# A change to a kernel

A Trainium2 kernel in Tile. Each change is traced through the code before it is run; then its result is given, and at the end why.

## The inputs

From the reference program:

~~~python
D_MODEL = 1024
BATCH = 1
SEQ = 512
DEPTH = 2
DEC_BATCH = 8
DEC_SEQ = 4
PAST_LEN = 1024
PAGE_SIZE = 128
WINDOW = 128
SWA_BLOCK = WINDOW
HD_A = 64
HQ_A = 8
HKV_A = 2
G_A = HQ_A // HKV_A
H_B = 4
DK_B = 64
DV_B = 128
GATE_RANK = 16
GATE_TAU = 16.0
GLA_CHUNK = 64
CONV_W = 3
D_FF = ((8 * D_MODEL // 3 + 127) // 128) * 128
N_EVEN = (DEPTH + 1) // 2
N_ODD = DEPTH // 2
EPS = 1e-6
SPLIT_EVEN = (HQ_A * HD_A, HKV_A * HD_A, HKV_A * HD_A, H_B * DK_B, H_B * DK_B, H_B * DV_B, H_B * DV_B, GATE_RANK)
D_IN_EVEN = sum(SPLIT_EVEN)
D_MIX_EVEN = HQ_A * HD_A + H_B * DV_B
kernel_name = "hybrid_swa_gla_shortconv_convffn_step"
_drawn_inputs = setup_inputs
def setup_inputs(seed: int = 0) -> dict:
    key = jax.random.key(seed)
    ks = jax.random.split(key, 24)
    f32 = jnp.float32
    D = D_MODEL
    F2 = 2 * D_FF
    def nrm(k, shape, scale):
        return jax.random.normal(k, shape, f32) * scale
    return {
        "x_prompt": nrm(ks[0], (BATCH, SEQ, D), 1.0),
        "x_sample": nrm(ks[1], (DEC_BATCH, DEC_SEQ, D), 1.0),
        "cache_swa_k": nrm(ks[2], (N_EVEN, DEC_BATCH, WINDOW, HKV_A, HD_A), 1.0),
        "cache_swa_v": nrm(ks[3], (N_EVEN, DEC_BATCH, WINDOW, HKV_A, HD_A), 1.0),
        "state_gla": nrm(ks[4], (N_EVEN, DEC_BATCH, H_B, DK_B, DV_B), 0.5),
        "state_conv": nrm(ks[5], (N_ODD, DEC_BATCH, CONV_W - 1, D), 1.0),
        "state_ffn": nrm(ks[6], (DEPTH, DEC_BATCH, CONV_W - 1, F2), 1.0),
        "norm_mix_pre": 1.0 + nrm(ks[7], (DEPTH, D), 0.05),
        "norm_mix_post": 1.0 + nrm(ks[8], (DEPTH, D), 0.05),
        "norm_ffn_pre": 1.0 + nrm(ks[9], (DEPTH, D), 0.05),
        "norm_ffn_post": 1.0 + nrm(ks[10], (DEPTH, D), 0.05),
        "w_in_even": nrm(ks[11], (N_EVEN, D, D_IN_EVEN), D ** -0.5),
        "w_gate_up": nrm(ks[12], (N_EVEN, GATE_RANK, H_B * DK_B), GATE_RANK ** -0.5),
        "b_gate": nrm(ks[13], (N_EVEN, H_B * DK_B), 0.1),
        "attn_sinks": nrm(ks[14], (N_EVEN, HQ_A), 0.5),
        "gla_norm": 1.0 + nrm(ks[15], (N_EVEN, H_B * DV_B), 0.05),
        "w_out_even": nrm(ks[16], (N_EVEN, D_MIX_EVEN, D), D_MIX_EVEN ** -0.5),
        "w_in_odd": nrm(ks[17], (N_ODD, D, 3 * D), D ** -0.5),
        "conv_w_odd": nrm(ks[18], (N_ODD, CONV_W, D), CONV_W ** -0.5),
        "w_out_odd": nrm(ks[19], (N_ODD, D, D), D ** -0.5),
        "ffn_up": nrm(ks[20], (DEPTH, D, F2), D ** -0.5),
        "ffn_conv_w": nrm(ks[21], (DEPTH, CONV_W, F2), CONV_W ** -0.5),
        "ffn_conv_b": nrm(ks[22], (DEPTH, F2), 0.02),
        "ffn_down": nrm(ks[23], (DEPTH, D_FF, D), D_FF ** -0.5),
    }
def setup_inputs(seed=0):
    import zlib
    import numpy as np
    out = dict(_drawn_inputs(seed))
    spreads = {}
    factors = {}
    for name, (base, spread) in spreads.items():
        noise = np.random.default_rng([zlib.crc32(name.encode()), seed]).standard_normal(out[name].shape)
        drawn = base * np.exp(spread * noise) if base else spread * noise
        out[name] = __import__('jax').numpy.asarray(drawn.astype(out[name].dtype))
    for name, factor in factors.items():
        out[name] = (out[name] * factor).astype(out[name].dtype)
    return out
~~~

## The kernel

This version passes the check below. Parts that the changes do not touch are left out, as marked.

~~~python
from contextlib import ExitStack
import numpy as np
import concourse.bacc as _bacc
import concourse.bass as bass
import concourse.tile as tile
from concourse import mybir
from concourse._compat import with_exitstack
from concourse.bass_utils import run_bass_kernel_spmd as _run
from concourse.masks import make_identity
F32 = mybir.dt.float32
F32R = mybir.dt.float32r
U32 = mybir.dt.uint32
AF = mybir.ActivationFunctionType
ALU = mybir.AluOpType
AX = mybir.AxisListType
P = 128
D = 1024
NC = D // P
TP = 512
NB, NT = 8, 4
TS = NB * NT
T = TP + TS
HALF = ((0, 256), (256, 288))
W = 128
HD = 64
F = 2816
FC = F // P
C2 = 2 * FC
PARTS = (4, 4, 4, 4, 2, 4)
RAW, PLAIN = 5, 6
UN = 4 * P
MID = T // 2
GLV = (64, 32, 16, 8, 4, 2, 1)
EPS = 1e-6
NEG = -1e30
AW = 568
SLOPES = [2.0 ** (-(i + 1)) for i in range(8)]
QA, KA, VA, QB, KB, VB, RB, GLR = 0, 512, 640, 768, 1024, 1280, 1792, 2304
def _constants():
    qi = np.arange(P)[:, None]
    sj = np.arange(2 * P)[None, :]
    dist = P + qi - sj
    ok = (dist >= 0) & (dist <= W)
    ndist = np.where(ok, -dist, 2.0 * NEG).astype(np.float32)
    rows = np.arange(P)
    n4, h, t = rows // 32, (rows // 4) % 8, rows % 4
    sl = np.array(SLOPES)[h]
    dbias = np.full((P, 2, P + TS), NEG, np.float32)
    for g in range(2):
        n = 4 * g + n4
        dc = W + t[:, None] - np.arange(P)[None, :]
        dbias[:, g, :P] = np.where(dc <= W, -sl[:, None] * dc, NEG)
        m = np.arange(TS)[None, :]
        dn = t[:, None] - (m % 4)
        dbias[:, g, P:] = np.where((m // 4 == n[:, None]) & (dn >= 0), -sl[:, None] * dn, NEG)
    hsel = (h[:, None] == np.arange(8)[None, :]).astype(np.float32)
    nsl = np.broadcast_to(-np.array(SLOPES)[None, :], (P, 8))
    j = np.arange(P)[:, None]
    i = np.arange(P)[None, :]
    tri = [(j <= i) / 16.0, (j > i) / 16.0]
    masks = []
    for hh in GLV:
        masks.append((j // (2 * hh) == i // (2 * hh)) & (j % (2 * hh) < hh) & (i % (2 * hh) >= hh))
    masks.append(j == i)
    blk = j // 4 == i // 4
    strii = [blk & (j <= i), blk & (j > i)]
    cat = np.concatenate(tri + masks, axis=1).astype(np.float32)
    small = np.concatenate([s[:, :32] / 16.0 for s in strii] + [(j // 4 == np.arange(8)[None, :])], axis=1)
    return (
        np.concatenate([ndist, dbias.reshape(P, -1), hsel, nsl], axis=1).astype(np.float32),
        np.concatenate([cat, small], axis=1).astype(np.float32),
    )
CA_N = 256 + 2 * (P + TS) + 16
CB_N = 10 * P + 32 * 2 + 8
@with_exitstack
def tile_hybrid_step(
    ctx,
    tc,
    x_prompt,
    x_sample,
    cache_k,
    cache_v,
    state_gla,
    state_conv,
    state_ffn,
    norm_mix_pre,
    norm_mix_post,
    norm_ffn_pre,
    norm_ffn_post,
    w_in_even,
    w_gate_up,
    b_gate,
    attn_sinks,
    gla_norm,
    w_out_even,
    w_in_odd,
    conv_w_odd,
    w_out_odd,
    ffn_up,
    ffn_conv_w,
    ffn_conv_b,
    ffn_down,
    const_a,
    const_b,
    y_prompt,
    y_sample,
    swa_k_p,
    swa_v_p,
    gla_p,
    conv_p,
    ffn_p,
    swa_k_s,
    swa_v_s,
    gla_s,
    conv_s,
    ffn_s,
):
    nc = tc.nc
    V, S, G, PE = nc.vector, nc.scalar, nc.gpsimd, nc.tensor
    cpool = ctx.enter_context(tc.tile_pool(name="cpool", bufs=1))
    apool = ctx.enter_context(tc.tile_pool(name="apool", bufs=48))
    wpool = ctx.enter_context(tc.tile_pool(name="wpool", bufs=10))
    kpool = ctx.enter_context(tc.tile_pool(name="kpool", bufs=2))
    hpool = ctx.enter_context(tc.tile_pool(name="hpool", bufs=6))
    vpool = ctx.enter_context(tc.tile_pool(name="vpool", bufs=8))
    pg = ctx.enter_context(tc.tile_pool(name="pg", bufs=5, space=bass.MemoryType.PSUM))
    px = ctx.enter_context(tc.tile_pool(name="px", bufs=3, space=bass.MemoryType.PSUM))
    uid = [0]
    def nm(s):
        uid[0] += 1
        return f"{s}{uid[0]}"
    def at(dt=F32, w=T, s="a"):
        return apool.tile([P, w], dt, tag="a", name=nm(s))
    def tt(w=T, s="t"):
        return apool.tile([P, w], F32, tag="t", name=nm(s), bufs=10)
    def sm_(w=256, s="m"):
        return hpool.tile([P, w], F32, tag="h", name=nm(s))
    def pst(s="ps"):
        return px.tile([P, 512], F32, tag="px", name=nm(s))
    def ht():
        return hpool.tile([P, 288], F32, tag="h", name=nm("h"))
    def vt_(n, s="v"):
        return vpool.tile([P, n], F32, tag="v", name=nm(s))
    def bc_mid(ap2, n):
        return ap2.unsqueeze(1).to_broadcast([ap2.shape[0], n, ap2.shape[1]])
    ident = cpool.tile([P, P], F32, tag="ident", name="ident")
    make_identity(nc, ident)
    ones = cpool.tile([P, 1], F32, tag="ones", name="ones")
    V.memset(ones, 1.0)
    warm = cpool.tile([P, 1], F32, tag="warm", name="warm")
    S.activation(warm, ones, AF.Square)
    mhalf = cpool.tile([P, 8], F32, tag="mhalf", name="mhalf")
    V.memset(mhalf, -0.5)
    def transpose(out, in_):
        k = in_.shape[0]
        PE.transpose(out, in_, ident[:k, :k])
    units = []
    wready = []
    hold = []
    vhold = []
    def raw_tile():
        return wpool.tile([P, UN], F32, tag="wr", name=nm("wr"), bufs=11)
    def prepare(upto, eng=V):
        while len(wready) <= min(upto, len(units) - 1):
            load = units[len(wready)]
            src = load()
            wl = wpool.tile([P, UN], F32R, tag="wl", name=nm("wl"))
            wh = wpool.tile([P, UN], F32R, tag="wh", name=nm("wh"))
            ins = S.activation(wh, src, AF.Copy)
            in_turn("hi", ins)
            if hold:
                behind(ins, hold[0])
            ins = eng.tensor_tensor(wl, src, wh.bitcast(F32), ALU.subtract)
            in_turn("lo" if eng is V else "lo_g", ins)
            if vhold and eng is V:
                behind(ins, vhold[0])
            if load in packed_units:
                wk, lk = (t.rearrange("p (k c) -> p k c", k=4) for t in (wh, wl))
                eng.tensor_copy(wk[:, :, 16:32], lk[:, :, 0:16])
            wready.append((wh, wl))
    packed_units = []
    turn = {}
    def in_turn(what, ins):
        if what in turn:
            behind(ins, turn[what])
        turn[what] = ins
    def unit(w, r0, c0, nkb=4):
        def load():
            wr = raw_tile()
            ins = nc.sync.dma_start(
                wr.rearrange("p (k c) -> p k c", k=nkb),
                w[r0 : r0 + nkb * P, c0 : c0 + UN // nkb].rearrange("(k p) c -> p k c", p=P),
            )
            in_turn("load", ins)
            return wr
        return load
    def cols(w, c0):
        return [unit(w, r0, c0) for r0 in (0, 4 * P)]
    def down(w, r0, nkb):
        if nkb == 8:
            return [u for m in range(NC) for u in cols(w, m * P)]
        step = 4 // nkb
        return [unit(w, r0, m * P, nkb) for m in range(0, NC, step)]
    def quads(w, c1, c2):
        t = {}
        def load(k, r0, c0):
            t[k] = unit(w, r0, c0)()
        def more(k, src):
            in_turn("sum", G.dma_start(t[k], src, accum_op=ALU.add))
        def rows(k, r0, c0):
            src = w[r0 : r0 + 4 * P, c0 : c0 + P].rearrange("(k p) c -> p k c", p=P)
            in_turn("sum", G.dma_start(t[k].rearrange("p (k c) -> p k c", k=4), src, accum_op=ALU.add))
        def first():
            load("a", 0, c1)
            load("s1", 0, c2)
            rows("s1", 4 * P, c2)
            load("s2", 0, c1)
            more("s2", t["s1"])
            load("b", 4 * P, c1)
            load("s3", 0, c1)
            rows("s3", 0, c2)
            load("s4", 4 * P, c1)
            more("s4", t["s2"])
            load("d", 4 * P, c2)
            return t["a"]
        return [first] + [lambda k=k: t[k] for k in ("s2", "s1", "b", "s3", "s4", "d")]
    nxt = [0]
    def mm3(ps, w, i, xh, xl, kb, n, sl, first, last, packed=False):
        wh, wl = w
        wh, wl = wh[:, i * P : i * P + P], wl[:, i * P : i * P + P]
        ins = PE.matmul(ps[:, :n], lhsT=wh, rhs=xh[kb][:, sl], start=first, stop=False, skip_group_check=True)
        for f in fences:
            f[0] -= 3 * n / 2400.0
            if f[0] < 0.0:
                behind(ins, f[1])
        PE.matmul(ps[:, :n], lhsT=wh, rhs=xl[kb][:, sl], start=False, stop=last and packed, skip_group_check=True)
        if not packed:
            PE.matmul(ps[:, :n], lhsT=wl, rhs=xh[kb][:, sl], start=False, stop=last, skip_group_check=True)
    fences = []
    def behind(ins, first):
        tc.add_manual_dep(
            ins.ins,
            first.ins.name,
            mybir.DependencyInfo(mybir.DependencyClass.NoSync, mybir.DependencyReason.DATA),
            reason="issue order",
        )
    def fence(ins, us):
        fences.append([us, ins])
    late = []
    def run(jobs, order, ahead=4, hook=None, tick=None, spare=()):
        base = nxt[0]
        nkb = jobs[0][0]
        per = 2 if nkb == 2 else 1
        nu = max(1, nkb // 4)
        nxt[0] += nu * len(jobs) // per
        def at_unit(j, kb):
            if per == 2:
                return base + j // 2, kb * 2 + j % 2
            return base + j * nu + kb // 4, kb % 4
        for grp in order:
            prepare(at_unit(max(j for j, _ in grp), nkb - 1)[0] + ahead)
            pss = []
            for j, hf in grp:
                pss.append(pst() if (j, hf) in spare else pg.tile([P, 512], F32, tag="pg", name=nm("pg")))
            for kb in range(nkb):
                if hook:
                    hook(kb)
                for (j, hf), ps in zip(grp, pss):
                    _, xh, xl, ev, *packed = jobs[j]
                    t0, n = HALF[hf]
                    u, i = at_unit(j, kb)
                    mm3(ps, wready[u], i, xh, xl, kb, n, slice(t0, t0 + n), kb == 0, kb == nkb - 1, *packed)
            while late and grp[0][1] == 1:
                late.pop(0)()
            for (j, hf), ps in zip(grp, pss):
                jobs[j][3](hf, ps)
            if tick:
                tick()
    def product(ps, xs, first, ahead=8):
        u = nxt[0]
        nxt[0] += 1
        prepare(u + ahead)
        xh, xl = zip(*xs)
        for kb in range(4):
            mm3(ps, wready[u], kb, xh, xl, kb, MID, slice(0, MID), first and kb == 0, kb == 3)
    def halves(n):
        return [[(j, hf)] for j in range(n) for hf in range(2)]
    def seq(n, j0=0):
        return [[(j, 0), (j, 1)] for j in range(j0, j0 + n)]
    def load_rows(parts):
        n = sum(r for _, r in parts)
        rows = tt(w=P, s="rows")
        k = 0
        for src, r in parts:
            nc.scalar.dma_start(rows[k : k + r, :], src)
            k += r
        return rows, n
    def to_cols(dst, rows, n):
        ps = pst()
        transpose(ps[:, :n], rows[:n, :])
        S.activation(dst, ps[:, :n], AF.Copy)
    def rstd_half(ss, bc, hf, lag=None):
        ps = pst()
        t0, n = HALF[hf]
        starts = (0, 128) if hf == 0 else (256, 384, T - P)
        k = len(starts)
        for i, s0 in enumerate(starts):
            ins = PE.matmul(ps[:, i : i + 1], lhsT=ss[:, s0 : s0 + P], rhs=ones, start=True, stop=True)
        if lag:
            fence(ins, lag[0])
        r = vt_(8, "r")
        V.tensor_scalar(r[:, :k], ps[:, :k], 1.0 / D, EPS, ALU.mult, ALU.add)
        G.tensor_tensor(r[:, :k], r[:, :k], mhalf[:, :k], ALU.pow)
        pb = ps[:, 16 : 16 + n]
        for i, s0 in enumerate(starts):
            lhs = r[:, i : i + 1].to_broadcast([P, P])
            if i == 2:
                ins = PE.matmul(pb[:, 256:288], lhsT=lhs, rhs=ident[:, 96:128], start=True, stop=True)
            else:
                ins = PE.matmul(pb[:, i * P : (i + 1) * P], lhsT=lhs, rhs=ident, start=True, stop=True)
        if lag:
            fence(ins, lag[1])
        S.activation(bc[:, t0 : t0 + n], pb, AF.Copy)
    xres = [cpool.tile([P, T], F32, tag=f"x{c}", name=f"xres{c}") for c in range(NC)]
    wi = w_in_even[0]
    def load_qa(c, r0):
        def load():
            wr = raw_tile()
            wv = wr.rearrange("p (k c) -> p k c", k=4)
            for kv in range(2):
                o = QA + 256 * kv + 64 * c
                nc.sync.dma_start(
                    wv[:, :, kv * 64 : kv * 64 + 64],
                    wi[r0 : r0 + 4 * P, o : o + 64].rearrange("(k p) c -> p k c", p=P),
                )
            return wr
        return load
    def load_glr(r0):
        def load():
            wr = raw_tile()
            G.memset(wr, 0.0)
            ins = nc.sync.dma_start(
                wr.rearrange("p (k c) -> p k c", k=4)[:, :, :16],
                wi[r0 : r0 + 4 * P, GLR : GLR + 16].rearrange("(k p) c -> p k c", p=P),
            )
            in_turn("load", ins)
            return wr
        packed_units.append(load)
        return load
    def load_out_even(m):
        def load():
            wr = raw_tile()
            for kv in range(2):
                nc.sync.dma_start(
                    wr.rearrange("p (k c) -> p k c", k=4)[kv * 64 : kv * 64 + 64, :, :],
                    w_out_even[0][256 * kv : 256 * kv + 256, m * P : m * P + P].rearrange("(c p) m -> p c m", p=64),
                )
            return wr
        return load
    units += cols(wi, KB)
    units += [load_glr(0), load_glr(4 * P)]
    for o in (KB + P, QB, QB + P, VB, VB + P, VB + 2 * P, VB + 3 * P, VA, KA):
# ... lines 363 to 369 left out
    def ffn_order():
        yield "raw", 0, RAW
        c0, done = 0, RAW
        for pi, n in enumerate(PARTS):
            upto = FC if pi >= len(PARTS) - 2 else max(RAW, c0 + n + 2) if pi else RAW
            for c in range(done, upto):
                yield "plain" if c < PLAIN else "pair", c, 1
            done = max(done, upto)
            yield "down", c0, n
            c0 += n
    def ffn_units(l):
        for kind, c, n in ffn_order():
            if kind == "down":
                units.extend(down(ffn_down[l], c * P, n))
            elif kind != "pair":
                for k in range(c, c + n):
                    units.extend(cols(ffn_up[l], k * P) + cols(ffn_up[l], F + k * P))
            else:
                units.extend(quads(ffn_up[l], c * P, F + c * P))
# ... lines 389 to 394 left out
    gv = cpool.tile([P, 92], F32, tag="gv", name="gv")
    xts = []
    def load_x(g):
        xt = []
        for hf in range(2):
            xt.append(wpool.tile([P, 2, 256], F32, tag="wh" if hf == 0 else "wl", name=nm("xt")))
            src = x_prompt[0].rearrange("(j p) d -> p j d", p=P)
            ins = nc.sync.dma_start(xt[hf], src[:, 2 * hf : 2 * hf + 2, g * 256 : g * 256 + 256])
            in_turn("load", ins)
        xts.append(xt)
    def load_unit(i):
        load, t = units[i], units[i]()
        units[i] = lambda: t
        if load in packed_units:
            packed_units.append(units[i])
# ... lines 410 to 423 left out
    def gcol(kind, l, c):
        k = kind * 16 + l * 8 + c
        return gv[:, k : k + 1]
    def new_x():
        return [at(F32R, s="xh") for _ in range(NC)], [at(F32R, s="xl") for _ in range(NC)]
    def split(h, lo, src, sl, g=None):
        if g is None:
            S.activation(h, src, AF.Copy)
            return V.tensor_tensor(lo, src, h.bitcast(F32), ALU.subtract)
        else:
            S.activation(h, src, AF.Copy, scale=g)
            V.scalar_tensor_tensor(lo, src, g, h.bitcast(F32), ALU.mult, ALU.subtract)
    def accum_sq(ss, src, c, sl, eng=None, after=None):
        if c == 0:
            S.activation(ss[:, sl], src, AF.Square)
        else:
            q = ht()
            n = sl.stop - sl.start
            S.activation(q[:, :n], src, AF.Square)
            eng = eng or (V if c == NC - 1 else G)
            ins = eng.tensor_tensor(ss[:, sl], ss[:, sl], q[:, :n], ALU.add)
            if after is not None:
                behind(ins, after)
            return ins
# ... lines 448 to 462 left out
    LAG_X = ((0.5, 2.0), (1.5, 3.0))
    xss = at(s="ss")
    def x_hook(kb):
        if kb == 0:
            x_chunk(0)
        for hf in range(2):
            t0, n = HALF[hf]
            accum_sq(xss, xres[kb][:, t0 : t0 + n], kb, slice(t0, t0 + n))
        if kb + 1 < NC:
            x_chunk(kb + 1)
# ... lines 473 to 485 left out
    LATER = 3
    EARLY = 5
    class Post:
        def __init__(self, kind, l, nxt_kind, nxt_l):
            self.kind, self.l, self.nk, self.nl = kind, l, nxt_kind, nxt_l
            self.m = [at(s="m") for _ in range(NC)]
            self.ss = self.bc = None
            self.cnt = [0, 0]
        def ev(self, m, first=True, last=True):
            def f(hf, ps):
                t0, n = HALF[hf]
                sl = slice(t0, t0 + n)
                if first:
                    self.out = S.activation(self.m[m][:, sl], ps[:, :n], AF.Copy)
                else:
                    V.tensor_tensor(self.m[m][:, sl], self.m[m][:, sl], ps[:, :n], ALU.add)
                if last:
                    src = ps[:, :n] if first else self.m[m][:, sl]
                    if self.ss is None:
                        self.ss, self.bc = at(s="pss"), at(s="pbc")
                    self.square(self.cnt[hf], src, hf, sl)
                    self.collect(m, hf, sl)
                    self.cnt[hf] += 1
                    if self.cnt[hf] == NC:
                        self.finish(hf)
            return f
        def square(self, m, src, hf, sl):
            self.total = accum_sq(self.ss, src, m, sl)
        def collect(self, m, hf, sl):
            pass
# ... lines 516 to 536 left out
            def chain(ins):
                if order:
                    behind(ins, order[-1])
                order.append(ins)
            def scaled(c):
                m = self.m[c][:, sl]
                chain(V.scalar_tensor_tensor(m, m, gcol(self.kind, self.l, c), self.bc[:, sl], ALU.mult, ALU.mult))
            def add(c):
                x = xres[c][:, sl]
                chain(V.tensor_tensor(x, x, self.m[c][:, sl], ALU.add))
                if self.nk is not None:
                    S.activation(self.xh[c][:, sl], x, AF.Copy, scale=gcol(self.nk, self.nl, c))
            def low(c):
                if self.nk is None:
                    return
                g, x = gcol(self.nk, self.nl, c), xres[c][:, sl]
                h, lo = self.xh[c][:, sl].bitcast(F32), self.xl[c][:, sl]
                if hf == 0 and c >= LATER:
                    self.later.append(lambda: V.scalar_tensor_tensor(lo, x, g, h, ALU.mult, ALU.subtract))
                else:
                    chain(V.scalar_tensor_tensor(lo, x, g, h, ALU.mult, ALU.subtract))
# ... lines 558 to 568 left out
        def next_norm(self, hf, cs, after=None):
            t0, n = HALF[hf]
            sl = slice(t0, t0 + n)
            for c in cs:
                accum_sq(self.nss, xres[c][:, sl], c, sl, V, after)
            if cs[-1] < NC - 1:
                return
            if hf == 0:
                rstd_half(self.nss, self.nbc, 0)
            else:
                late.append(lambda: rstd_half(self.nss, self.nbc, 1))
    class Final(Post):
        BLOCKS = (256, 384)
        def turn(self, pool, src, g, t0):
            ps = pool.tile([P, 512], F32, tag=pool.name, name=nm("pt"))
            for k in range(4):
                transpose(ps[:, k * P : k * P + P], src[4 * g + k][:, t0 : t0 + P])
            return ps
        def block(self, t, c):
            k = (c % 2) * P + (c // 2) * TS
            return t[:, k : k + TS]
        def turn_sample(self, pool, src):
            ps = pool.tile([P, 512], F32, tag=pool.name, name=nm("pt"))
            for k in (0, P):
                transpose(ps[:, k : k + P], src[:, k : k + P])
            return ps
        def begin(self):
            self.x = []
            for t0 in self.BLOCKS:
                x = at(w=512, s="xt")
                V.tensor_copy(x, self.turn(px, xres, 0, t0))
                self.x.append([x])
            xs, self.ms = tt(w=256, s="xs"), tt(w=256, s="ms")
            for c in range(NC):
                G.tensor_copy(self.block(xs, c), xres[c][:, TP:T])
            self.xs = at(w=256, s="xt")
            S.activation(self.xs, self.turn_sample(px, xs)[:, :256], AF.Copy)
        def square(self, m, src, hf, sl):
            if hf == 0 or m < NC - 2:
                accum_sq(self.ss, src, m, sl)
                return
            q = ht()
            self.sq = S.activation(q, src, AF.Square)
            self.total = V.tensor_tensor(self.ss[:, sl], self.ss[:, sl], q, ALU.add)
        def scaled_out(self, m):
            gain = gcol(self.kind, self.l, m)
            sl = slice(256, TP)
            V.tensor_scalar(self.block(self.ms, m), self.m[m][:, TP:T], gain, None, ALU.mult)
            ins = S.activation(self.m[m][:, sl], self.m[m][:, sl], AF.Copy, scale=gain)
            if m >= NC - 2:
                behind(ins, self.sq)
# ... lines 620 to 632 left out
        def out_first(self, g, after):
            for j in range(2):
                ps = self.turn(px, xres, g, j * P)
                o = tt(w=512, s="o")
                if after:
                    behind(V.tensor_copy(o, ps), after[j])
                else:
                    S.activation(o, ps, AF.Copy)
                (nc.sync if j == 0 else nc.scalar).dma_start(
                    y_prompt[0, j * P : j * P + P, g * 512 : g * 512 + 512], o
                )
        def finish(self, hf):
# ... lines 645 to 649 left out
            ps = pg.tile([P, 512], F32, tag="pg", name=nm("pt"))
# ... lines 651 to 675 left out
    def even_mixer(xh, xl, bc, post):
# ... lines 677 to 684 left out
        U, L = cb0[:, 0:P], cb0[:, P : 2 * P]
# ... lines 686 to 688 left out
        sink = cpool.tile([P, 8], F32, tag="sink", name="sink")
        nsink = cpool.tile([P, 8], F32, tag="nsink", name="nsink")
        srow = cpool.tile([P, 2], F32, tag="srow", name="srow")
# ... lines 692 to 710 left out
        def sl_(hf):
            t0, n = HALF[hf]
            return slice(t0, t0 + n), n
        def ev_to(get, scale=None, rows=P):
            def f(hf, ps):
                sl, n = sl_(hf)
                dst = get()
                if scale is None:
                    V.tensor_tensor(dst[:rows, sl], ps[:rows, :n], bc[:rows, sl], ALU.mult)
                else:
                    V.scalar_tensor_tensor(dst[:rows, sl], ps[:rows, :n], scale, bc[:rows, sl], ALU.mult, ALU.mult)
            return f
        raw = []
        def ev_raw(get, rows=P):
            def f(hf, ps):
                sl, n = sl_(hf)
                dst = get()[:rows, sl]
                hold[:] = [S.activation(dst, ps[:rows, :n], AF.Copy)]
                raw.append((hf, dst, bc[:rows, sl]))
            return f
        def ev_list(lst, i, scale=None):
            def get():
                if lst[i] is None:
                    lst[i] = at(s="ev")
                return lst[i]
            return ev_to(get, scale)
        def ev_rb(c):
            def f(hf, ps):
                sl, n = sl_(hf)
                if sr[c] is None:
                    sr[c] = at(s="sr")
                V.tensor_tensor(sr[c][:, sl], ps[:, :n], bc[:, sl], ALU.mult)
                S.activation(sr[c][:, sl], sr[c][:, sl], AF.Silu)
                S.activation(sr[c][:, sl], sr[c][:, sl], AF.Copy, scale=gv[:, 64 + c : 65 + c])
            return f
# ... lines 746 to 748 left out
        def split_oa(hf):
            sl, _ = sl_(hf)
            for c in range(4):
                hh, hl = ohl(c)
                split(hh[:, sl], hl[:, sl], oa[c][:, sl], None)
        def ohl(c):
            if oh[c] is None:
                oh[c], ol[c] = at(F32R, s="oh"), at(F32R, s="ol")
            return oh[c], ol[c]
# ... lines 758 to 788 left out
        def cumsums():
# ... lines 790 to 792 left out
            for hb in range(2):
# ... lines 794 to 807 left out
                e = cpool.tile([P, 12], F32, tag=f"eb{hb}", name=nm("eb"))
# ... lines 809 to 846 left out
        def halfs(t, h):
            return t.rearrange("p (n s h) -> p n s h", s=2, h=h)
        def level_exps(h, n):
            es = []
            for hb in range(2):
                e = tt(s="e")
                bv, ev = halfs(st["b"][hb][:, :n], h), halfs(e[:, :n], h)
                ref = bv[:, :, 0, h - 1 : h].to_broadcast([P, n // (2 * h), h])
                V.tensor_tensor(ev[:, :, 0, :], ref, bv[:, :, 0, :], ALU.subtract)
                V.tensor_tensor(ev[:, :, 1, :], bv[:, :, 1, :], ref, ALU.subtract)
                S.activation(e[:, :n], e[:, :n], AF.Exp)
                es.append(e)
            return es
# ... lines 860 to 917 left out
            def merge(dst, ps, mask, par, k):
                m = halfs(mask, h)[:, :, 1, :]
                V.copy_predicated(
                    dst.rearrange("p (k n s h) -> p k n s h", k=k, s=2, h=h)[:, :, :, 1, :],
                    m.unsqueeze(1).to_broadcast([m.shape[0], k, m.shape[1], h]).bitcast(U32),
                    ps.rearrange("p (k r n h) -> p k r n h", k=k, r=2, h=h)[:, :, par],
                )
# ... lines 925 to 985 left out
        def head_out(o, m, t0, pool=px):
            pt = pool.tile([P, 512], F32, tag=pool.name, name=nm("pt"))
# ... lines 988 to 1012 left out
        def gla_chunk(j):
# ... lines 1014 to 1039 left out
            pS = pg.tile([P, 512], F32, tag="pg", name=nm("pS"))
# ... lines 1041 to 1238 left out
            def p_t(kv):
                for hf in range(o0 // P, 2):
                    ps = pst()
                    for c in range(4):
                        transpose(ps[:, c * P : c * P + P], sv[kv * 4 + c][:, hf * P : hf * P + P])
                    pts[kv, hf] = tt(w=512, s="pt")
                    S.activation(pts[kv, hf], ps, AF.Copy)
# ... lines 1246 to 1262 left out
        def decode():
            KT = [tt(w=512, s="KT") for _ in range(2)]
# ... lines 1265 to 1284 left out
            K = P + TS
# ... lines 1286 to 1310 left out
            V.reciprocal(sm, sm)
            for g in range(2):
                V.tensor_scalar(s3[:, g, :], s3[:, g, :], sm[:, g : g + 1], None, ALU.mult)
            yield
            ps = pst()
            for g in range(2):
                transpose(ps[:, g * P : g * P + P], s3[:, g, 0:P])
                transpose(ps[:TS, 256 + g * P : 256 + g * P + P], s3[:, g, P:K])
            pt = tt(w=512, s="dpt")
            S.activation(pt[:, :256], ps[:, :256], AF.Copy)
            V.tensor_copy(pt[:TS, 256:], ps[:TS, 256:])
            yield
            po = pst()
            PE.matmul(po[:, :256], lhsT=st["nv"][:TS, 0:P], rhs=pt[:TS, 256:512], start=True, stop=False)
            for n in range(NB):
                PE.matmul(
                    po[:, n * 32 : n * 32 + 32],
                    lhsT=vc[n // 4][:, n % 4, :],
                    rhs=pt[:, n * 32 : n * 32 + 32],
                    start=False,
                    stop=n == NB - 1,
                )
            p5 = po[:, :256].rearrange("p (n k c t) -> p n k c t", n=NB, k=2, c=4)
            for c in range(4):
                for kv in range(2):
                    r = slice(64 * kv, 64 * kv + 64)
                    V.tensor_copy(oa[c][r, TP:T].rearrange("p (n t) -> p n t", t=4), p5[r, :, kv, c, :])
        kb[0] = at(s="ev")
        jobs = [(8, xh, xl, ev_raw(lambda: kb[0])), (8, xh, xl, ev_raw(lambda: glrT, rows=64), True)]
        jobs += [(8, xh, xl, ev_list(kb, 1))]
        jobs += [(8, xh, xl, ev_list(qb, i, 0.125)) for i in range(2)]
        jobs += [(8, xh, xl, ev_list(vb, c)) for c in range(4)]
        jobs += [(8, xh, xl, ev_to(lambda: va)), (8, xh, xl, ev_to(lambda: ka))]
        jobs += [(8, xh, xl, ev_list(qa, c)) for c in range(4)]
        jobs += [(8, xh, xl, ev_rb(c)) for c in range(4)]
        pos = [0]
        threads = []
        def tick():
            for g in list(threads):
                if next(g, 1) is not None:
                    threads.remove(g)
        pace = [1.0, 0.0]
        def paced():
            pace[1] += pace[0]
            while pace[1] >= 1.0 - 1e-6:
                pace[1] -= 1.0
                tick()
        def step(n, rate=1.0, hook=None):
            js = jobs[pos[0] : pos[0] + n]
            pos[0] += n
            pace[0] = rate
            if hook:
                run(js, [[(j, hf) for j in range(n) for hf in range(2)]], 4, hook)
            else:
                run(js, halves(n), 6, tick=paced)
        def drain():
            while threads:
                tick()
        def gla():
            st["on"] = []
            yield from vtoks()
            for j in range(4):
                gla_chunk(j)
                yield
            yield from gla_sample()
        ticks = [0]
        def attention():
            blocks = [attn_block(b) for b in range(4)]
            for b in range(5):
                for k in range(3):
                    if b < 4:
                        next(blocks[b])
                    if b > 0:
                        next(blocks[b - 1], 0)
                    ticks[0] += 1
                    yield
        step(2, hook=x_hook)
        for hf in range(2):
            rstd_half(xss, bc, hf, LAG_X[hf])
            for h, dst, b in raw:
                if h == hf:
                    G.tensor_tensor(dst, dst, b, ALU.mult)
        load_norms()
        even_consts()
        step(2)
        hold.clear()
        threads.append(gates())
        step(2)
        drain()
        threads.append(cumsums())
        step(2)
        drain()
        threads.append(levels())
        step(4, 2.0)
        drain()
        g = gla()
        threads.append(g)
        threads.append(kv_tok())
        step(4, 1.0)
        threads.append(attention())
        step(2, 1.0)
        heads = [0]
        def head(n):
            while heads[0] < min(n, len(st["on"])):
                for _ in head_out(*st["on"][heads[0]]):
                    pass
                heads[0] += 1
        started = [head_out(*st["on"][i], pg) for i in range(2)]
        for _ in range(3):
            for h in started:
                next(h)
        heads[0] = 2
        step(1, 1.0)
        for h in started:
            next(h)
        groups = [0]
        def second():
            paced()
            groups[0] += 1
            if groups[0] >= 2:
                head(5)
            if groups[0] == 8:
                while g in threads:
                    if next(g, 1) is not None:
                        threads.remove(g)
                head(5)
                pace[0] = 0.75
            if groups[0] == 4:
                threads.append(decode())
        pace[0] = 1.25
        run([(4, oh[4:], ol[4:], post.ev(m, True, False)) for m in range(8)], ALL8, tick=second)
        while ticks[0] < 9:
            tick()
        ffn_rows(0)
        split_oa(0)
        groups[0] = 0
        def third():
            paced()
            groups[0] += 1
            if groups[0] == 5:
                drain()
                split_oa(1)
        pace[0] = 1
        run([(4, oh[:4], ol[:4], post.ev(m, False, True)) for m in range(8)], ALL8, tick=third)
    early = {}
    def ffn_rows(l):
        cw = cpool.tile([P, 2, 2 * C2], F32, tag="cw", name=nm("cw"))
        wr = ffn_conv_w[l].rearrange("i (c p) -> (i c) p", p=P)
        br = ffn_conv_b[l : l + 1].rearrange("e (c p) -> (e c) p", p=P)
        for i, parts in enumerate(([(wr[0 : 2 * C2], 2 * C2)], [(wr[2 * C2 :], C2), (br, C2)])):
            to_cols(cw[:, i, :], *load_rows(parts))
        NR = NB * 2 * C2
        rows = [raw_tile().rearrange("p (j f) -> p j f", j=4) for _ in range(2)]
        src = state_ffn[l].rearrange("n i (c p) -> (n i c) p", p=P)
        nc.scalar.dma_start(rows[0], src[0 : 4 * P].rearrange("(j p) f -> p j f", p=P))
        nc.scalar.dma_start(rows[1][:, 0, :], src[4 * P : 5 * P])
        nc.scalar.dma_start(rows[1][: NR - 5 * P, 1, :], src[5 * P :])
        stT = kpool.tile([P, NR], F32, tag="k", name=nm("stT"))
        for g in range(2):
            ps = pst()
            n = 0
            for k in range(4 * g, min(6, 4 * g + 4)):
                m = min(P, NR - k * P)
                transpose(ps[:, n : n + m], rows[g][:m, k % 4, :])
                n += m
            S.activation(stT[:, g * 512 : g * 512 + n], ps[:, :n], AF.Copy)
        early["ffn", l] = (cw, stT)
    def odd_rows():
        stT = cpool.tile([P, NB * 2 * 8], F32, tag="scT", name="scT")
        to_cols(stT, *load_rows([(state_conv[0].rearrange("n i (c p) -> (n i c) p", p=P), P)]))
        early["odd"] = stT
    def ffn(l, xh, xl, bc, post):
        cw, stT = early["ffn", l]
        def cv(i, c):
            return cw[:, i // 2, (i % 2) * C2 + c : (i % 2) * C2 + c + 1]
        stv = stT.rearrange("p (n i c) -> p n i c", n=NB, i=2)
        uc = kpool.tile([P, 18 * C2], F32, tag="k", name=nm("uc"))
        ucv = uc.rearrange("p (g i c) -> p g i c", g=9, i=2)
        us = {}
        gs = {}
        ready = {}
        work = []
        put_off = []
        lagging = {RAW - 1, FC - 1} | {sum(PARTS[:i]) + 1 for i in range(2, len(PARTS) - 1)}
        def value(c):
            if c in lagging:
                put_off.append(lambda: conv(FC + c))
            else:
                conv(FC + c)
        def smp(t):
            return t[:, TP + 2 : TP + 2 + 6 * NB].rearrange("p (n k) -> p n k", k=6)
        def tv(t, t0=TP):
            return t[:, t0 : t0 + TS].rearrange("p (n t) -> p n t", t=NT)
        def convolve(c):
            if c < FC:
                conv(c)
            else:
                value(c - FC)
        def open_u(c):
            u = us[c] = tt(w=AW, s="u")
            G.memset(u[:, 0:2], 0.0)
            G.tensor_copy(smp(u)[:, :, 0:2], stv[:, :, :, c])
            return u
        def ev(c, scaled=True):
            def f(hf, ps):
                u = us[c] if c in us else open_u(c)
                if not scaled:
                    t0, n = HALF[hf]
                    S.activation(u[:, 2 + t0 : 258 + t0], ps[:, 0:256], AF.Copy)
                    if hf == 1:
                        S.activation(smp(u)[:, :, 2:6], tv(ps, 256), AF.Copy)
                        convolve(c)
                    return
                if hf == 0:
                    V.tensor_tensor(u[:, 2:258], ps[:, 0:256], bc[:, 0:256], ALU.mult)
                    return
                V.tensor_tensor(u[:, 258:514], ps[:, 0:256], bc[:, 256:512], ALU.mult)
                V.tensor_tensor(smp(u)[:, :, 2:6], tv(ps, 256), tv(bc), ALU.mult)
                convolve(c)
            return f
        def conv(c):
            u = us[c]
            G.tensor_copy(ucv[:, :, :, c], u[:, TP : TP + 54].rearrange("p (g k) -> p g k", k=6)[:, :, 0:2])
            y = tt(w=AW, s="y")
            S.activation(y[:, 0:560], u[:, 2:562], AF.Identity, scale=cv(2, c), bias=cv(3, c))
            V.scalar_tensor_tensor(y[:, 0:560], u[:, 1:561], cv(1, c), y[:, 0:560], ALU.mult, ALU.add)
            V.scalar_tensor_tensor(y[:, 0:560], u[:, 0:560], cv(0, c), y[:, 0:560], ALU.mult, ALU.add)
            if c < FC:
                S.activation(y[:, 0:560], y[:, 0:560], AF.Gelu_apprx_tanh)
            us[c] = y
            if c >= FC:
                ya, yb = us.pop(c - FC), us.pop(c)
                g, gl = at(F32R, s="gh"), at(F32R, s="gl")
                V.tensor_tensor(ya[:, 0:560], ya[:, 0:560], yb[:, 0:560], ALU.mult)
                split(g[:, 0:TP], gl[:, 0:TP], ya[:, 0:TP], None)
                ready[c - FC] = split(tv(g), tv(gl), smp(ya)[:, :, 0:4], None)
                gs[c - FC] = (g, gl)
        xq = {k: [None] * 4 for k in ("11", "21", "22", "t1", "t2", "t3", "t4")}
        lo_h, hi_h = slice(0, MID), slice(MID, T)
        qd = [None] * 6
        q4 = [None] * 2
        def normed(c):
            x = tt(s="xn")
            ins = V.scalar_tensor_tensor(x, xres[c], gcol(2, l, c), bc, ALU.mult, ALU.mult)
            behind(ins, ready[PARTS[0] - 1])
            behind(S.activation(xh[c], x, AF.Copy), post.out)
            V.tensor_tensor(xl[c], x, xh[c].bitcast(F32), ALU.subtract)
            return x
        def operand(name, k, h, lo, sl):
            xq[name][k] = (h[:, sl], lo[:, sl])
        def normal(k):
            xa, xb = normed(k), normed(k + 4)
            operand("11", k, xh[k], xl[k], lo_h)
            operand("t4", k, xh[k], xl[k], hi_h)
            operand("21", k, xh[k + 4], xl[k + 4], lo_h)
            operand("22", k, xh[k + 4], xl[k + 4], hi_h)
            qd[k] = at(s="qd")
            if k % 2 == 0:
                qd[4 + k // 2], q4[k // 2] = at(s="qd"), at(s="q4")
            r = (lo_h, hi_h)[k % 2]
            u, v = qd[k], qd[4 + k // 2]
            V.tensor_tensor(u[:, lo_h], xa[:, lo_h], xa[:, hi_h], ALU.subtract)
            V.tensor_tensor(u[:, hi_h], xb[:, hi_h], u[:, lo_h], ALU.add)
            V.tensor_tensor(v[:, r], xa[:, hi_h], xb[:, hi_h], ALU.subtract)
            V.tensor_tensor(q4[k // 2][:, r], u[:, hi_h], xb[:, lo_h], ALU.subtract)
        def parts(i):
            h, lo = at(F32R, s="qh"), at(F32R, s="ql")
            split(h, lo, qd[i], None)
            names = [("t1", i), ("t2", i)] if i < 4 else [("t3", 2 * i - 8), ("t3", 2 * i - 7)]
            for (name, k), sl in zip(names, (lo_h, hi_h)):
                operand(name, k, h, lo, sl)
        def last_operand(k):
            split(xh[k][:, hi_h], xl[k][:, hi_h], q4[k // 2][:, (lo_h, hi_h)[k % 2]], None)
        def bank():
            return pg.tile([P, 512], F32, tag="pg", name=nm("pg"))
        def pair(c):
            h = slice(0, MID)
            pa, pb, pc, pd = bank(), bank(), bank(), bank()
            p1, p5, u2, u3 = ht(), ht(), ht(), ht()
            ua, ub = open_u(c), open_u(FC + c)
            product(pa, xq["11"], True)
            S.activation(p1[:, h], pa[:, h], AF.Copy)
            product(pb, xq["t2"], True)
            V.tensor_tensor(u2[:, h], p1[:, h], pb[:, h], ALU.subtract)
            product(pc, xq["t1"], True)
            S.activation(p5[:, h], pc[:, h], AF.Copy)
            product(pa, xq["21"], False)
            S.activation(ua[:, 2 : 2 + MID], pa[:, h], AF.Copy)
            product(pb, xq["t3"], False)
            V.tensor_tensor(u3[:, h], pb[:, h], p1[:, h], ALU.subtract)
            product(pc, xq["22"], False)
            n = TP - MID
            V.tensor_tensor(ua[:, 2 + MID : 2 + TP], pc[:, :n], u2[:, :n], ALU.add)
            V.tensor_tensor(smp(ua)[:, :, 2:6], tv(pc, n), tv(u2, n), ALU.add)
            conv(c)
            product(pd, xq["t4"], True)
            V.tensor_tensor(ub[:, 2 + MID : 2 + TP], u3[:, :n], p5[:, :n], ALU.subtract)
            V.tensor_tensor(smp(ub)[:, :, 2:6], tv(u3, n), tv(p5, n), ALU.subtract)
            V.tensor_tensor(ub[:, 2 : 2 + MID], u3[:, h], pd[:, h], ALU.subtract)
            value(c)
        def tick():
            if work:
                work.pop(0)()
        for kind, c0, n in ffn_order():
            if kind == "raw":
                jobs = []
                for c in range(c0, c0 + n):
                    jobs += [(8, xh, xl, ev(c)), (8, xh, xl, ev(FC + c))]
                run(jobs, FIRST4 + seq(len(jobs) - 5, 5), spare=SPARE)
                work += [lambda k=k: normal(k) for k in range(3)]
                put_off.append(lambda: normal(3))
            elif kind == "plain":
                work += [lambda i=i: (parts(i), parts(i + 1), parts(i + 2)) for i in (0, 3)]
                run([(8, xh, xl, ev(c, False)) for c in (c0, FC + c0)], seq(2), tick=tick)
                for k in range(4):
                    last_operand(k)
            elif kind == "pair":
                pair(c0)
            else:
                last = c0 + n == FC
                gh = [gs[c][0] for c in range(c0, c0 + n)]
                gl = [gs[c][1] for c in range(c0, c0 + n)]
                if last:
                    out_states(uc, ffn_p[l, 0].rearrange("i (c p) -> (i c) p", p=P),
                               ffn_s[l].rearrange("n i (c p) -> (n i c) p", p=P), 2 * C2)
                    if isinstance(post, Final):
                        post.begin()
                    else:
                        odd_rows()
                if not work:
                    work.append(lambda: None)
                work += put_off
                put_off.clear()
                jobs = [(n, gh, gl, post.ev(m, c0 == 0, last)) for m in range(8)]
                run(jobs, ALL8 if last else seq(8), tick=tick)
    def out_states(uc, dst_p, dst_s, n0):
        total = 9 * n0
        spans = [(0, n0)] + [(r, min(r + P, total)) for r in range(n0, total, P)]
        for g in range(0, len(spans), 4):
            ps = pst()
            o = tt(w=512, s="so")
            for i, (r0, r1) in enumerate(spans[g : g + 4]):
                transpose(ps[: r1 - r0, i * P : i * P + P], uc[:, r0:r1])
            for i, (r0, r1) in enumerate(spans[g : g + 4]):
                c = slice(i * P, i * P + P)
                S.activation(o[: r1 - r0, c], ps[: r1 - r0, c], AF.Copy)
                if r0 == 0:
                    nc.scalar.dma_start(dst_p, o[:n0, c])
                else:
                    nc.scalar.dma_start(dst_s[r0 - n0 : r1 - n0], o[: r1 - r0, c])
    FIRST4 = [[(j, 0) for j in range(5)], [(j, 1) for j in range(3)]]
    FIRST4 += [[(j, 1)] for j in range(3, 5)]
    SPARE = [(j, 1) for j in range(1, 3)]
    def odd_mixer(xh, xl, bc, post):
        stT = early["odd"]
        stv = stT.rearrange("p (n i c) -> p n i c", n=NB, i=2)
        uc = cpool.tile([P, 18 * 8], F32, tag="ucc", name="ucc")
        ucv = uc.rearrange("p (g i c) -> p g i c", g=9, i=2)
        bc2 = at(s="bc2")
        S.activation(bc2[:, :256], bc[:, :256], AF.Square)
        late.append(lambda: S.activation(bc2[:, 256:], bc[:, 256:], AF.Square))
        zh = [None] * NC
        zl = [None] * NC
        tmp = {}
        def smp(t):
            return t[:, TP + 2 : TP + 2 + 6 * NB].rearrange("p (n k) -> p n k", k=6)
        def tv(t, t0=TP):
            return t[:, t0 : t0 + TS].rearrange("p (n t) -> p n t", t=NT)
        def wc(i, c):
            k = 68 + i * 8 + c
            return gv[:, k : k + 1]
        def ev(kind, c):
            def f(hf, ps):
                t0, n = HALF[hf]
                sl = slice(t0, t0 + n)
                if kind == 0:
                    if hf == 0:
                        tmp["s", c] = tt(s="s1")
                        u = tt(w=AW, s="cu")
                        G.memset(u[:, 0:2], 0.0)
                        G.tensor_copy(smp(u)[:, :, 0:2], stv[:, :, :, c])
                        tmp["u", c] = u
                    V.tensor_tensor(tmp["s", c][:, sl], ps[:, :n], bc2[:, sl], ALU.mult)
                    return
                u = tmp["u", c]
                if kind == 1:
                    s1 = tmp["s", c]
                    if hf == 0:
                        tmp["y", c] = tt(w=AW, s="y")
                        V.tensor_tensor(u[:, 2:258], ps[:, 0:256], s1[:, 0:256], ALU.mult)
                    else:
                        V.tensor_tensor(u[:, 258:514], ps[:, 0:256], s1[:, 256:512], ALU.mult)
                        V.tensor_tensor(smp(u)[:, :, 2:6], tv(ps, 256), tv(s1), ALU.mult)
                        G.tensor_copy(
                            ucv[:, :, :, c], u[:, TP : TP + 54].rearrange("p (g k) -> p g k", k=6)[:, :, 0:2]
                        )
                    y = tmp["y", c]
                    a, e = (0, 256) if hf == 0 else (256, 560)
                    S.activation(y[:, a:e], u[:, a + 2 : e + 2], AF.Copy, scale=wc(2, c))
                    for i in (1, 0):
                        V.scalar_tensor_tensor(y[:, a:e], u[:, a + i : e + i], wc(i, c), y[:, a:e], ALU.mult, ALU.add)
                    V.tensor_tensor(y[:, a : a + 256], y[:, a : a + 256], bc[:, a : a + 256], ALU.mult)
                    if hf == 1:
                        V.tensor_tensor(smp(y)[:, :, 0:4], smp(y)[:, :, 0:4], tv(bc), ALU.mult)
                    return
                y = tmp["y", c]
                if hf == 0:
                    zh[c], zl[c] = at(F32R, s="zh"), at(F32R, s="zl")
                    tmp["z", c] = tt(s="z")
                z = tmp["z", c]
                V.tensor_tensor(z[:, t0 : t0 + 256], ps[:, 0:256], y[:, t0 : t0 + 256], ALU.mult)
                if hf == 1:
                    V.tensor_tensor(tv(z), tv(ps, 256), smp(y)[:, :, 0:4], ALU.mult)
                split(zh[c][:, sl], zl[c][:, sl], z[:, sl], None)
            return f
        jobs = []
        for c in range(NC):
            jobs += [(8, xh, xl, ev(k, c)) for k in range(3)]
        run(jobs, FIRST4 + seq(24 - 5, 5), spare=SPARE)
        out_states(uc, conv_p[0, 0].rearrange("i (c p) -> (i c) p", p=P),
                   conv_s[0].rearrange("n i (c p) -> (n i c) p", p=P), 16)
        ffn_rows(1)
        run([(8, zh, zl, post.ev(m)) for m in range(8)], LAST8)
    p1 = Post(1, 0, 2, 0)
    even_mixer(xh, xl, bc, p1)
    p2 = Post(3, 0, 0, 1)
# ... lines 1737 to 1741 left out
_INS = (
# ... lines 1743 to 1767 left out
_OUTS = {
# ... lines 1769 to 1781 left out
def _build(arrays):
    nc = _bacc.Bacc("TRN2", target_bir_lowering=False, num_devices=1, dynamic_dma_scratch_size=4096)
    aps = []
    for name, a in arrays.items():
        aps.append(nc.dram_tensor(name, a.shape, mybir.dt.from_np(a.dtype), kind="ExternalInput").ap())
    for name, shape in _OUTS.items():
        aps.append(nc.dram_tensor(name, shape, F32, kind="ExternalOutput").ap())
    with tile.TileContext(nc, schedule_with_timeline_sim=True) as tc:
        tile_hybrid_step(tc, *aps)
    return nc
def kernel(**inputs):
    arrays = {n: np.ascontiguousarray(np.asarray(inputs[n])) for n in _INS}
    arrays["const_a"], arrays["const_b"] = _constants()
    nc = _build(arrays)
    r = _run(nc, [arrays], core_ids=[0])
    return tuple(r.results[0][n] for n in _OUTS)
~~~

## The check

Each version is built for the chip and then run in the instruction-level simulator with its race detector on. The run must end, and the outputs must be finite and agree with the reference within bounds. A version can fail by a data race, a semaphore race, a deadlock, NaN or inf, wrong values, a read of memory that it has not written, or a refusal by the build. The simulator fills memory that was never written with NaN and refuses most reads of bytes that still belong to an earlier tile. Tile gives a tile its slot at its first write; tiles of one tag take their slots in the order in which the code first writes them, while other ready work may be reordered; a deadlock over slots is found when the kernel is built.

## Change 1, to the kernel above

~~~diff
--- before.py
+++ after.py
@@ -118,7 +118,7 @@
     nc = tc.nc
     V, S, G, PE = nc.vector, nc.scalar, nc.gpsimd, nc.tensor
     cpool = ctx.enter_context(tc.tile_pool(name="cpool", bufs=1))
-    apool = ctx.enter_context(tc.tile_pool(name="apool", bufs=48))
+    apool = ctx.enter_context(tc.tile_pool(name="apool", bufs=38))
     wpool = ctx.enter_context(tc.tile_pool(name="wpool", bufs=10))
     kpool = ctx.enter_context(tc.tile_pool(name="kpool", bufs=2))
     hpool = ctx.enter_context(tc.tile_pool(name="hpool", bufs=6))
@@ -159,7 +159,7 @@
     hold = []
     vhold = []
     def raw_tile():
-        return wpool.tile([P, UN], F32, tag="wr", name=nm("wr"), bufs=11)
+        return wpool.tile([P, UN], F32, tag="wr", name=nm("wr"), bufs=20)
     def prepare(upto, eng=V):
         while len(wready) <= min(upto, len(units) - 1):
             load = units[len(wready)]
~~~

### Trace

1. Hunk 1 changes the default `bufs` of `apool` from 48 to 38. This sets the slot count of tag "a", used by `at()`. Tag "t" of the same pool has its own `bufs=10` and is untouched. Hunk 2 raises tag "wr" of `wpool` from 11 to 20 buffers. Tags "wl" and "wh" keep 10. No shape, PSUM bank, index or engine changes.

2. Space. An "a" slot is T = 544 fp32 = 2176 bytes per partition, so ten fewer return 21760 bytes. A "wr" slot is `UN` = 512 fp32 = 2048 bytes, so nine more take 18432 bytes. The total falls by 3328 bytes. The SBUF budget closes on that difference.

3. Does a deeper "wr" ring break anything? Tiles of the tag are still first written in code order: `load()` by DMA, `rows` in `ffn_rows`. More slots only remove waits on older tiles. In `quads`, `t["s1"]`, `t["s2"]` and the rest keep their references until `prepare` reads them; the accumulating DMAs stay chained through the tiles they touch. The `G.memset(wr, 0.0)` in `load_glr` still precedes its DMA on the same tile. Nothing in this hunk takes away an ordering.

4. Do 38 "a" slots cover the peak? The place to count is `ffn`, whose live tiles are mostly printed. `ffn_order` runs by hand with `PARTS` (4, 4, 4, 4, 2, 4), `RAW` 5, `PLAIN` 6:
 - raw 0..4;
 - pi=0: `upto` = 5, so no more pieces; down 0..3;
 - pi=1: `upto` = max(5, 4+4+2) = 10, so plain 5, pairs 6, 7, 8, 9; down 4..7;
 - pi=2: `upto` = 14, pairs 10..13; down 8..11;
 - pi=4: `upto` = 22, pairs up to 21; pi=5 ends with down 18..21, `last`.

5. Tiles held through the pair phase. `normed` rewrites `xh[c]` and `xl[c]` in place, and `operand("11"...)`, `"21"`, `"22"`, `"t4"` keep slices of all sixteen; `product(pa, xq["11"], True)` and its fellows read them until pair 21. That is 16. `parts(i)` for i = 0..5 makes `h, lo = at(F32R, s="qh"), at(F32R, s="ql")`, 12 tiles holding "t1", "t2", "t3", also read until pair 21. That is 28.

6. The accumulators: `post.ev(m, c0 == 0, last)` writes `self.m[m]` first in down 0..3 and adds in every later down, with the final read after down 18..21. Eight tiles, so 36. Transients are left aside: `xn`, `qd` and `q4` end once their readers have run, and `bc` is not read by the pairs.

7. The products: `conv` with c >= FC makes `g, gl = at(F32R, s="gh"), at(F32R, s="gl")` per column chunk. Down 4..7 builds `gh` and `gl` from chunks 4..7, and `mm3` contracts over all four in one accumulation group for each of eight m and two halves. These 8 tiles are live together at that down, since the first job reads all four and the last job reads them again. 36 + 8 = 44. With chunks 8 and 9 written earlier in code order it is 36 + 12 = 48, exactly the old count. 38 leaves two slots, one pair of `g` and `gl`.

8. Could reordering avoid the need? The 16 + 12 operands free only after the products of pair 21. To run those ahead of down 4..7, pairs would have to pass through tag "t", with 10 slots: `open_u` takes one for each of `ua` and `ub`, `conv` takes a `y` for each. `ya` is needed as input to `split(g...)`, so it cannot be let go while `g` waits for a slot. Ten slots cannot carry the many pairs still to come. The `self.m` tiles cannot free either, as the later downs read them. Tag "a" tiles take slots in code order, so the `g` tiles of chunks 4..9 are not skipped.

9. The resulting cycle: a later `g` waits for a slot; the held slots wait on later products, on down 4..7 reading its `g` tiles, or on later downs; down 4..7 waits for those very `g` writes. The cycle is reached with `l` = 0 and depends on no data or timing.

10. Earlier demand, in `even_mixer`, is partly left out, so whether its peak already passes 38 is not decided here; that would be the same kind of failure. Slot reuse itself waits for releases, so no stale read or race arises in place of the stall.

11. Weighing: hunk 2 and the space total close. The slot demand of at least 44 in `ffn` against 38 is certain on every schedule and is found while slots are assigned at build. The forecast is a deadlock over tag "a".

Verdict before the run: it deadlocks (chance of passing: 3 in 100).

### Result

The version deadlocked.

~~~text
DeadlockException: Deadlock detected!
Tile xq221_1047 (needed by I-1051, InstMemset from kernel.py::948) is waiting for a slot of tag 'a' of pool 'apool' (bufs=38); all of that tag's slots are held by b177_846, b183_888, bc41_168, ca54_181, ca55_182, cb56_183, cb57_184, cb58_185, es197_946, es199_951, ev131_554, ev140_619, ev149_684, ev167_779, ev176_844, ev195_941, ev213_1038, ev64_194, qe180_856, qe186_898, xh25_152, xh26_153, xh27_154, xh28_155, xh29_156, xh30_157, xh31_158, xh32_159, xl33_160, xl34_161, xl35_162, xl36_163, xl37_164, xl38_165, xl39_166, xl40_167, xq219_1045, xq220_1046.
Tile ps228_1079 (needed by I-1080, InstMatmult from kernel.py::890) is waiting for a slot of tag 'px' of pool 'px' (bufs=3); all of that tag's slots are held by ps225_1061, ps226_1067, ps227_1073.
Tile xd271_1353 (needed by I-1354, InstTensorTensor from kernel.py::865) is waiting for a slot of tag 't' of pool 'apool' (bufs=10); all of that tag's slots are held by e267_1331, e268_1335, xd231_1093, xd232_1098, xd238_1151, xd239_1156, xd251_1223, xd252_1228, xd258_1281, xd259_1286.
Tile wh320_1661 (needed by I-1662, InstActivation from kernel.py::169) is waiting for a slot of tag 'wh' of pool 'wpool' (bufs=10); all of that tag's slots are held by wh208_1003, wh211_1010, wh242_1165, wh245_1172, wh262_1295, wh265_1302, wh282_1429, wh285_1436, wh301_1555, wh304_1561.
Tile wr575_3163 (needed by I-3164, InstDMACopy from kernel.py::354) is waiting for a slot of tag 'wr' of pool 'wpool' (bufs=20); all of that tag's slots are held by wr318_1658, wr321_1664, wr340_1793, wr343_1799, wr357_1918, wr360_1924, wr377_2048, wr380_2054, wr401_2186, wr404_2192, wr431_2365, wr434_2371, wr476_2633, wr483_2686, wr504_2763, wr520_2849, wr533_2916, wr543_2959, wr562_3131, wr563_3132.
Tile pg295_1507 (needed by I-1508, InstMatmult from kernel.py::231) is waiting for a slot of tag 'pg' of pool 'pg' (bufs=5); all of that tag's slots are held by pg246_1175, pg253_1233, pg266_1305, pg273_1363, pg286_1439.
[cut]
~~~

## Why change 1 failed

Another version passed the same check. Against the failing version:

~~~diff
--- before.py
+++ after.py
@@ -118,7 +118,7 @@
     nc = tc.nc
     V, S, G, PE = nc.vector, nc.scalar, nc.gpsimd, nc.tensor
     cpool = ctx.enter_context(tc.tile_pool(name="cpool", bufs=1))
-    apool = ctx.enter_context(tc.tile_pool(name="apool", bufs=38))
+    apool = ctx.enter_context(tc.tile_pool(name="apool", bufs=44))
     wpool = ctx.enter_context(tc.tile_pool(name="wpool", bufs=10))
     kpool = ctx.enter_context(tc.tile_pool(name="kpool", bufs=2))
     hpool = ctx.enter_context(tc.tile_pool(name="hpool", bufs=6))
@@ -147,6 +147,8 @@
     make_identity(nc, ident)
     ones = cpool.tile([P, 1], F32, tag="ones", name="ones")
     V.memset(ones, 1.0)
+    zeros = cpool.tile([P, 2], F32, tag="zeros", name="zeros")
+    V.memset(zeros, 0.0)
     warm = cpool.tile([P, 1], F32, tag="warm", name="warm")
     S.activation(warm, ones, AF.Square)
     mhalf = cpool.tile([P, 8], F32, tag="mhalf", name="mhalf")
@@ -159,7 +161,7 @@
     hold = []
     vhold = []
     def raw_tile():
-        return wpool.tile([P, UN], F32, tag="wr", name=nm("wr"), bufs=20)
+        return wpool.tile([P, UN], F32, tag="wr", name=nm("wr"), bufs=14)
     def prepare(upto, eng=V):
         while len(wready) <= min(upto, len(units) - 1):
             load = units[len(wready)]
@@ -1508,8 +1510,8 @@
                 value(c - FC)
         def open_u(c):
             u = us[c] = tt(w=AW, s="u")
-            G.memset(u[:, 0:2], 0.0)
-            G.tensor_copy(smp(u)[:, :, 0:2], stv[:, :, :, c])
+            S.activation(u[:, 0:2], zeros, AF.Copy)
+            S.activation(smp(u)[:, :, 0:2], stv[:, :, :, c], AF.Copy)
             return u
         def ev(c, scaled=True):
             def f(hf, ps):
@@ -1530,9 +1532,9 @@
             return f
         def conv(c):
             u = us[c]
-            G.tensor_copy(ucv[:, :, :, c], u[:, TP : TP + 54].rearrange("p (g k) -> p g k", k=6)[:, :, 0:2])
             y = tt(w=AW, s="y")
             S.activation(y[:, 0:560], u[:, 2:562], AF.Identity, scale=cv(2, c), bias=cv(3, c))
+            S.activation(ucv[:, :, :, c], u[:, TP : TP + 54].rearrange("p (g k) -> p g k", k=6)[:, :, 0:2], AF.Copy)
             V.scalar_tensor_tensor(y[:, 0:560], u[:, 1:561], cv(1, c), y[:, 0:560], ALU.mult, ALU.add)
             V.scalar_tensor_tensor(y[:, 0:560], u[:, 0:560], cv(0, c), y[:, 0:560], ALU.mult, ALU.add)
             if c < FC:
~~~

The reported fault is too few slots for tag "a" after `apool`'s `bufs=48` became `bufs=38`. The rule, that each tag has only `bufs` slots and a tile waits until one is free, is in the code and the message. Tile `xq221_1047`, for an `InstMemset`, waits for tag "a" while all 38 slots are held: 16 `xh`/`xl`, `bc41`, five `ca`/`cb`, eight `ev`, two `b`, two `qe`, two `es`, and `xq219`, `xq220`. The names place this in `even_mixer`; the lines that create `xq`, `qe`, `es` and `ca`/`cb` are left out.

The printed jobs show why the large group stays: `jobs += [(8, xh, xl, ev_rb(c)) for c in range(4)]` reads all 16 operands last, after the `step(4, 2.0)` that follows `threads.append(levels())`. Those later products likely cannot proceed: tag "pg" is full with five banks, and their evacuations likely need "a" tiles that come after `xq221` in code order. The message does not name that pair.

Hunk 1 of the repair gives 44 slots, which removes the stall. Hunk 3 takes "wr" from 20 to 14: six slots of 2048 bytes, 12288 back against 6 × 2176 = 13056 spent. It pays for all but 768 bytes, which the 3328 that change 1 had freed cover. Hunks 2, 4 and 5 neither add nor free an "a" slot.

On a chip. The build stops while the instructions are being ordered, so no program exists and nothing reaches a chip.

The trace in hindsight. Right outcome by a wrong place: the trace put the stall in `ffn`, but the message shows the mixer's `xq221_1047`. Steps 7 to 9 decided it. Step 9, "The cycle is reached with `l` = 0", is false: the build stopped before `ffn`. Step 7, "it is 36 + 12 = 48, exactly the old count", is false as a demand: the version with 44 passes, and the pair tiles of chunks 8 and 9 can wait while down 4..7 runs. Its "written earlier in code order" is also false for chunk 9: `lagging` holds 9, so `put_off` moves that chunk's `g` and `gl` into down 4..7. Step 11, "found while slots are assigned", names the `ffn` demand, which was not what stopped it. The 44 count itself recounts (16 + 12 + 8 + 8) and exceeds 38, but that stall is not run. Step 10 left the mixer open on left-out lines; the result settles it.

To carry over. When a change cuts the `bufs` of a tag shared by several phases, count the tiles that must be live together in each phase, leaving out those that can wait, and start with operands held for a phase's last products, since the first phase in which that count exceeds `bufs` stops the build.
